# A change to a kernel

A Trainium2 kernel in raw Bass. Each change is traced through the code before it is run; then its result is given, and at the end why.

## The inputs

From the reference program:

~~~python
D_MODEL = 1024
BATCH = 1
SEQ = 1024
DEPTH = 2
DEC_BATCH = 8
DEC_SEQ = 1
PAST_LEN = 8192
PAGE_SIZE = 128
N_EVEN = (DEPTH + 1) // 2
N_ODD = DEPTH // 2
S5_WIDTH = D_MODEL // 2
S5_GROUP = 16
S5_GROUPS = S5_WIDTH // S5_GROUP
S5_STATE = 64
MLA_HEADS = 16
MLA_NOPE = 64
MLA_ROPE = 32
MLA_V = 64
MLA_Q_LORA = 384
MLA_KV_LORA = 256
MLA_THETA = 10000.0
MLA_SCALE = 1.0 / math.sqrt(MLA_NOPE + MLA_ROPE)
SWA_HEADS = 16
SWA_KV_HEADS = 4
SWA_HD = 64
SWA_GQ = SWA_HEADS // SWA_KV_HEADS
WINDOW = 128
ROT_DIM = SWA_HD // 4
ROPE_THETA = 500000.0
SWA_SCALE = 1.0 / math.sqrt(SWA_HD)
D_FF = 2816
CONV_W = 3
EPS = 1e-6
NEG = -1e30
Q_BLOCK = 128
EVEN_IN = S5_WIDTH + MLA_Q_LORA + MLA_KV_LORA + MLA_ROPE
EVEN_MIX = S5_WIDTH + MLA_HEADS * MLA_V
ODD_IN = (SWA_HEADS + 2 * SWA_KV_HEADS) * SWA_HD
ODD_MIX = SWA_HEADS * SWA_HD
kernel_name = 'hybrid_s5_mla_swa_convffn_step'
~~~

The reference program's inputs, by name, type and shape:

~~~text
x_prompt: float32 [1, 1024, 1024]
x_sample: float32 [8, 1, 1024]
page_table: int32 [8, 64]
state_s5_re: float32 [1, 8, 32, 64]
state_s5_im: float32 [1, 8, 32, 64]
cache_mla_ckv: float32 [1, 640, 128, 256]
cache_mla_krope: float32 [1, 640, 128, 32]
cache_swa_k: float32 [1, 8, 128, 4, 64]
cache_swa_v: float32 [1, 8, 128, 4, 64]
state_ffn_conv: float32 [2, 8, 2, 2816]
norm_mix: float32 [2, 1024]
norm_ffn: float32 [2, 1024]
final_norm: float32 [1024]
e_w_in: float32 [1, 1024, 1184]
e_s5_lam_re: float32 [1, 32, 64]
e_s5_lam_im: float32 [1, 32, 64]
e_s5_log_dt: float32 [1, 32]
e_s5_b_re: float32 [1, 32, 64, 16]
e_s5_b_im: float32 [1, 32, 64, 16]
e_s5_c_re: float32 [1, 32, 16, 64]
e_s5_c_im: float32 [1, 32, 16, 64]
e_s5_d: float32 [1, 512]
e_s5_w_glu: float32 [1, 512, 512]
e_s5_b_glu: float32 [1, 512]
e_q_norm: float32 [1, 384]
e_w_uq: float32 [1, 384, 16, 96]
e_kv_norm: float32 [1, 256]
e_w_uk: float32 [1, 256, 16, 64]
e_w_uv: float32 [1, 256, 16, 64]
e_w_out: float32 [1, 1536, 1024]
o_w_in: float32 [1, 1024, 1536]
o_sinks: float32 [1, 16]
o_w_out: float32 [1, 1024, 1024]
f_w_gate: float32 [2, 1024, 2816]
f_w_up: float32 [2, 1024, 2816]
f_conv_w: float32 [2, 3, 2816]
f_conv_b: float32 [2, 2816]
f_w_down: float32 [2, 2816, 1024]
~~~

## The kernel

This version passes the check below. Parts that the changes do not touch are left out, as marked.

~~~python
import math
from contextlib import ExitStack
import numpy as np
import concourse.bass as bass
from concourse import mybir
F32 = mybir.dt.float32
F32R = mybir.dt.float32r
I32 = mybir.dt.int32
ALU = mybir.AluOpType
ACT = mybir.ActivationFunctionType
AX = mybir.AxisListType.X
P = 128
D = 1024
KD = D // P
T = 1024
NS = 8
NT = T + NS
TT = NT // 3
QB = T // P
# ... lines 20 to 29 left out
NOPE, ROPE, DV = 64, 32, 64
# ... lines 31 to 35 left out
MLA_SCALE = 1.0 / float(np.sqrt(NOPE + ROPE))
# ... lines 37 to 40 left out
        self.eng, self.sem, self.n, self.local = eng, sem, start, 0
    def mark(self, ins):
        self.n = self.n + 1
        self.local += 1
        ins.then_inc(self.sem, 1)
    def settle(self):
        self.eng.wait_ge(self.sem, self.n)
    def link(self, ins):
        self.mark(ins)
        self.settle()
# ... lines 51 to 58 left out
        self.nc, self.ones = nc, ones
# ... lines 60 to 85 left out
    def products(self, pe, s, n, kc, x_hi, x_lo, before=()):
# ... lines 87 to 99 left out
def build(nc, A, O):
    with ExitStack() as outer:
        def scope(ctx):
            def sb(name, shape, dt=F32):
                return ctx.enter_context(nc.sbuf_tensor("sb_" + name, shape, dt))
            def ps(name, shape, dt=F32):
                return ctx.enter_context(nc.psum_tensor("ps_" + name, shape, dt))
            return sb, ps
        def sem(name):
            return outer.enter_context(nc.semaphore(name))
        osb, _ = scope(outer)
        const_in = sem("const_in")
        ones = osb("ones", [P, P])
        slabs = Slabs(nc, osb, sem, ones)
        ident = osb("ident", [P, P])
        swap16 = osb("swap16", [P, P])
# ... lines 116 to 125 left out
        dve_chain, act_chain, pool_chain = sem("dve_chain"), sem("act_chain"), sem("pool_chain")
        chain_at = {"dve": 0, "act": 0, "pool": 0}
        V = nc.vector
# ... lines 129 to 133 left out
            def _(sp):
                sp.dma_start(ident[:, :], A["ident"]).then_inc(const_in, 16)
                sp.dma_start(swap16[:, :], A["swap16"]).then_inc(const_in, 16)
                sp.dma_start(gains[:, :], A["gains"]).then_inc(const_in, 16)
                sp.dma_start(gq[:, :], A["gq"]).then_inc(const_in, 16)
                sp.wait_ge(const_in, CONST_LOADS * 16)
            @block.vector
            def _(dve):
                nc.vector.memset(ones[:, :], 1.0)
                nc.vector.memset(eps[:, :], EPS)
                for s in range(2):
                    dve.sem_inc(slabs.split_done[s], 1)
                    dve.sem_inc(slabs.mm_done[s], 1)
                    dve.sem_inc(slabs.free[s], 1)
        v3 = lambda ap: ap.rearrange("p (a b) -> p a b", a=3)
# ... lines 149 to 201 left out
        dtv, mag, mag4, zr, zi, den, am, v1, v2, lr, th, va = (vec[:, q, :] for q in range(12))
# ... lines 203 to 206 left out
        with ExitStack() as ctx:
# ... lines 208 to 224 left out
            with nc.Block() as block:
# ... lines 226 to 242 left out
                def _(pool):
                    with pool.Fori(0, 5) as i:
                        for s in range(2):
                            slabs.split(pool, s, i + n0, KD)
# ... lines 247 to 266 left out
                def _(act):
# ... lines 268 to 287 left out
                    for i, (r, width) in enumerate(((q_r, QL), (kv_r, KVL))):
                        for t in range(3):
                            act.wait_ge(lat_sum, 3 * i + t + 1)
                            nc.scalar.activation(r[:, thirds[t]], tot(t), ACT.Sqrt, scale=1.0 / width,
                                                 bias=eps[:, 0:1]).then_inc(lat_root, 1)
                @block.vector
                def _(dve):
# ... lines 295 to 323 left out
                    def double(j, n0, n1):
# ... lines 325 to 327 left out
                        c0, s0 = tab[:, 0, :, n0:n1], tab[:, 1, :, n0:n1]
# ... lines 329 to 340 left out
                    def scale(i, r, c0, cols, g0):
# ... lines 342 to 382 left out
        zsb, _ = scope(mid)
        mix5 = zsb("mix5", [P, 4, NT])
        with ExitStack() as ctx:
# ... lines 386 to 391 left out
            hh = late("s5_hh", [P, 2, 2, 4, NC5 + 4])
# ... lines 393 to 406 left out
            s_done, s_read, h_done = sem("s5_s_done"), sem("s5_s_read"), sem("s5_h_done")
# ... lines 408 to 410 left out
            with nc.Block() as block:
                @block.sync
                def _(sp):
                    for dst, src in ((bw[:, :, :, :], "s5_b"), (cw[:, :, :, :], "s5_c"),
                                     (dskip[:, :], "s5_d"), (h0[:, :, :, :], "s5_h0")):
                        sp.dma_start(dst, A[src]).then_inc(par_in, 16)
                    sp.wait_ge(hs_done, 1)
                    store(sp, O["s5_s"].rearrange("r p s n -> p r s n"), hs[:, :, :, :])
                    sp.wait_ge(fin_done, 1)
                    store(sp, O["s5_p"].rearrange("r p s -> p r s"), sp_out[:, :, :])
                    sp.wait_ge(out_sem, stores[0])
                @block.tensor
                def _(pe):
                    MM = nc.tensor.matmul
# ... lines 425 to 435 left out
                    for l in range(1, LC):
                        b0 = (0, 6, 4, 6)[l]
# ... lines 438 to 473 left out
                    def local(q):
                        b0 = 4 + 2 * (q % 2)
# ... lines 476 to 484 left out
                    def carried(q):
                        b0 = 4 + 2 * (q % 2)
# ... lines 487 to 514 left out
                def _(act):
# ... lines 516 to 521 left out
                    for l in range(1, LC):
                        b0 = (0, 6, 4, 6)[l]
# ... lines 524 to 526 left out
                    for q in range(4):
                        b0 = 4 + 2 * (q % 2)
# ... lines 529 to 537 left out
                def _(dve):
# ... lines 539 to 560 left out
                    pr, pi = (lambda e: pw[:, 0, e, :]), (lambda e: pw[:, 1, e, :])
# ... lines 562 to 578 left out
                    over = lambda ap, n: ap.unsqueeze(1).broadcast_to((P, n, NTILE5, 32))
# ... lines 580 to 611 left out
                    c0, c1 = over(czw[:, 0], 4), over(czw[:, 1], 4)
# ... lines 613 to 628 left out
                    for q in range(4):
# ... lines 630 to 632 left out
                        dve.wait_ge(s_done, q + 1)
# ... lines 634 to 665 left out
                        V.tensor_copy(last[:, :, 4 * q:4 * q + 4], hh[:, q % 2, :, :, NC5 + 3])
                    b8 = lambda v: v.unsqueeze(2).broadcast_to((P, NTILE5, NS))
                    for r, (zs, zo, a0, a1, op) in enumerate(((zr, zi, ar, ai, ALU.subtract), (zi, zr, ai, ar, ALU.add))):
# ... lines 669 to 674 left out
                        tt(hs[:, r], x8[:, 0], x8[:, 2], ALU.add)
                    ts(nhi[:, :, :], hs[:, 1], -1.0, None, ALU.mult)
                    dve.sem_inc(hs_done, 1)
                    for r, (a0, a1, op) in enumerate(((zr, zi, ALU.subtract), (zi, zr, ALU.add))):
                        V.tensor_tensor(v1, last[:, 0, :], a0, ALU.mult)
                        tt(v2, last[:, 1, :], a1, ALU.mult)
                        tt(sp_out[:, r, :], v1, v2, op)
                    dve.sem_inc(fin_done, 1)
                    chain_at["dve"] = ch.n
        with ExitStack() as ctx:
# ... lines 685 to 687 left out
            w_in, mm_done, gate_done = sem("glu_w_in"), sem("glu_mm_done"), sem("glu_gate_done")
            with nc.Block() as block:
                @block.sync
                def _(sp):
                    sp.dma_start(wg[:, :, :, :], A["s5_wglu"].rearrange("m p k c -> p m k c")).then_inc(w_in, 16)
                    sp.dma_start(bg[:, :], A["s5_bglu"]).then_inc(w_in, 16)
                @block.tensor
                def _(pe):
                    pe.wait_ge(w_in, 32)
                    for m in range(4):
                        if m >= 2:
                            pe.wait_ge(gate_done, m - 1)
                        for t in range(3):
                            for k in range(4):
                                last_mm = nc.tensor.matmul(out[:, m % 2, t, 0:TT], wg[:, m, k, :],
                                                           mix5[:, k, t * TT:(t + 1) * TT], start=k == 0, stop=k == 3)
                        last_mm.then_inc(mm_done, 1)
                @block.scalar
                def _(act):
                    act.wait_ge(w_in, 32)
                    for m in range(4):
                        act.wait_ge(mm_done, m + 1)
                        nc.scalar.activation(gate[:, m, :].rearrange("p (a b) -> p a b", a=3), out[:, m % 2, :, 0:TT],
                                             ACT.Sigmoid, bias=bg[:, m:m + 1]).then_inc(gate_done, 1)
                @block.vector
                def _(dve):
                    dve.wait_ge(mm_done, 4)
                    for m in range(4):
                        dve.wait_ge(gate_done, m + 1)
                        nc.vector.tensor_tensor(mix5[:, m, :], mix5[:, m, :], gate[:, m, :], ALU.mult)
        mixa = zsb("mixa", [P, 8, NT])
        qs = zsb("mla_qs", [NOPE + ROPE, H, NS])
        sel = zsb("dec_sel", [P, H])
        wukT = z[0:NOPE, 0:4, :].rearrange("p a t -> p (a t)")[:, 0:H * KVL].rearrange("p (h c) -> p h c", h=H)
        wuv = slabs.raw.rearrange("p s k m -> p s (k m)")
        dec_w_in, pages_in = sem("dec_w_in"), sem("dec_pages_in")
        rotary = ExitStack()
        outer.enter_context(rotary)
        rot = rotary.enter_context(nc.sbuf_tensor("sb_rot_mla", [P, 2, NT], F32))
        rot_in = sem("rot_in")
        HG, QK = 4, NOPE + ROPE
        with ExitStack() as ctx:
# ... lines 730 to 760 stand in the diff
                    sp.dma_start(mask[:, :, :], A["masks"]).then_inc(mask_in, 16)
                    sp.dma_start(rot[:, :, :], A["rot_mla"]).then_inc(rot_in, 16)
                    with sp.Fori(0, 4) as gi:
# ... lines 764 to 993 stand in the diff
        NCH, CP = 8, 8
        NQ = CP // 4
        SLOTS = 4
        CW = KVL + ROPE
        HP = 32
        with ExitStack() as ctx:
            sb, ps = scope(ctx)
            page_row = sb("dec_page_row", [1, NS * PAGES], I32)
            ql, qr4 = sb("dec_ql", [P, 2, NS, H]), sb("dec_qr4", [P, NS, H])
            qc, qd = sb("dec_qc", [P, 2, HP]), sb("dec_qd", [P, 4, HP])
            cn = sb("dec_cn", [P, 2, NS, H])
            ck = sb("dec_ck", [P, SLOTS, CP, CW])
            kr = sb("dec_kr", [P, 2, CP, ROPE])
            kT = sb("dec_kT", [P, NQ, P])
            cT = sb("dec_cT", [P, NQ, 2, 4, P])
            prob, probT = sb("dec_prob", [P, 2, NQ * P]), sb("dec_probT", [P, 2, NQ * P])
            m_all, l_all, o_all = sb("dec_m", [P, NS]), sb("dec_l", [P, NS]), sb("dec_o", [P, NS, KVL])
            cmax, mnew = sb("dec_cmax", [P, 1]), sb("dec_mnew", [P, 1])
            nbias, drop, decay, rs = (sb("dec_" + n, [P, 2]) for n in ("nbias", "drop", "decay", "rs"))
# ... lines 1013 to 1017 left out
            kr_done, q_ready, mx_done = sem("dec_kr_done"), sem("dec_q_ready"), sem("dec_mx")
            ta_ev, td_ev = sem("dec_ta_ev"), sem("dec_td_ev")
            s_done = sem("dec_s")
            p_done, pt_done, o_ev = sem("dec_p"), sem("dec_pt"), sem("dec_o_ev")
            pt_ev = sem("dec_pt_ev")
            pv_done = sem("dec_pv")
            t_done = sem("dec_t")
            batches = []
            for c in range(NCH):
                batches.append((c, None, 0))
                batches += [(c, q, half) for q in range(NQ) for half in range(2)]
            NB = len(batches)
            assert NB % 4 == 0
            index = batches.index
            V = nc.vector
            def previous(n, c, before):
                return (n, c - 1) if c else None if before is None else (before, NCH - 1)
            with nc.Block() as block:
                @block.sync
                def _(sp):
                    sp.dma_start(page_row[:, :], A["pages"].rearrange("(o n) p -> o (n p)", o=1)).then_inc(pages_in, 16)
                    sp.wait_ge(pages_in, 16)
                    with sp.Fori(0, NS) as n:
                        for c in range(NCH):
                            sp.wait_ge(pv_done, n * NCH + (c + 1))
                            _, numbers = nc.values_load_multi_w_load_instructions(
                                page_row[0:1, bass.ds(n * PAGES + c * CP, CP)], engines=[mybir.EngineType.SP],
                                min_val=0, max_val=POOL_PAGES - 1,
                                skip_runtime_bounds_check_because="page numbers name pages of the pool")
                            for pg, page in enumerate(numbers):
                                sp.dma_start(ck[:, c % SLOTS, pg, :], A["cache"][bass.ds(page, 1)].rearrange("a s c -> s (a c)")
                                             ).then_inc(page_in[(c % SLOTS) * NQ + pg // 4], 16)
                @block.tensor
                def _(pe):
                    MM = nc.tensor.matmul
                    pe.sem_inc(pv_done, 4)
# ... lines 1054 to 1071 left out
                    def turn(n, c, q):
                        if q is None:
                            pe.wait_ge(kr_done, n * NCH + (c + 1))
                        for half in range(1 if q is None else 2):
                            b = index((c, q, half))
                            pe.wait_ge([ta_ev, td_ev][b % 2], n * (NB // 2) + (b // 2 + 1))
# ... lines 1078 to 1081 left out
                            m.then_inc(t_done, 1)
                    def scores(n, c, q):
                        if q == 0:
                            b = index((c, None, 0))
                            pe.wait_ge([ta_ev, td_ev][b % 2], n * (NB // 2) + (b // 2 + 3))
# ... lines 1087 to 1089 left out
                        for half in range(2):
                            b = index((c, q, half))
                            pe.wait_ge([ta_ev, td_ev][b % 2], n * (NB // 2) + (b // 2 + 3))
# ... lines 1093 to 1098 left out
                        m.then_inc(s_done, 1)
# ... lines 1100 to 1105 left out
                    def values(n, c):
                        pe.wait_ge(pt_ev, n * NCH + (c + 2))
                        pe.wait_ge(o_ev, n * NCH + (c + 2))
                        for q in range(NQ):
                            for k in range(4):
                                m = MM(bank[HP * k:HP * (k + 1), 6, 0:KVL], probT[:, c % 2, q * P + HP * k:q * P + HP * (k + 1)],
                                       ck[:, c % SLOTS, 4 * q + k, 0:KVL], start=q == 0, stop=q == NQ - 1)
                        m.then_inc(pv_done, 1)
# ... lines 1114 to 1131 left out
                    nc.tensor.transpose(bank[0:NS, 7, 0:P], m_all[:, :], ident[:, :]).then_inc(pe_i, 1)
                    pe.wait_ge(dve_i, 4)
                    nc.tensor.transpose(bank[:, 5, 0:NS], top.rearrange("p a h -> p (a h)"), ident[0:NS, 0:NS]).then_inc(pe_i, 1)
# ... lines 1135 to 1148 left out
                def _(pool):
                    one = ones[:, 0:ROPE].unsqueeze(1).broadcast_to((P, CP, ROPE))
                    with pool.Fori(0, NS) as n:
                        for c in range(NCH):
                            for quad in range(NQ):
                                pool.wait_ge(page_in[(c % SLOTS) * NQ + quad], n * 128 + (c // SLOTS + 1) * 64)
                            pool.wait_ge(s_done, n * NCH * NQ + (c * NQ + 1))
                            nc.gpsimd.tensor_tensor(kr[:, c % 2], ck[:, c % SLOTS, :, KVL:CW], one, ALU.mult).then_inc(kr_done, 1)
                def read_out(eng, copy, n, parity, c, q, sem_ev):
                    for half in range(1 if q is None else 2):
# ... lines 1159 to 1161 left out
                        eng.wait_ge(t_done, n * NB + (b + 1))
                        eng.wait_ge(s_done, n * NCH * NQ + (c * NQ + (4 if q is None else q + 3)))
                        dst = kT[:, :, :] if q is None else cT[:, q, half, :, :]
                        copy(dst, bank[:, b % 4, 0:(NQ if q is None else 4) * P].rearrange("p (a b) -> p a b", b=P)).then_inc(sem_ev, 1)
                @block.scalar
                def _(act):
                    act.sem_inc(ta_ev, 2)
                    act.sem_inc(p_done, 2)
                    act.sem_inc(pt_ev, 1)
                    def exponential(n, c):
                        act.wait_ge(mx_done, n * NCH + (c + 1))
# ... lines 1173 to 1175 left out
                        nc.scalar.activation(prob[:, c % 2, :], bank[:, 4 + c % 2, 0:NQ * P], ACT.Exp, scale=MLA_SCALE,
                                             bias=nbias[:, k], accum_out=rs[:, k])
                        nc.scalar.activation(decay[:, k], drop[:, k], ACT.Exp, scale=MLA_SCALE).then_inc(p_done, 1)
                    def turned_probs(n, c):
                        act.wait_ge(pt_done, n * NCH + (c + 3))
                        act.wait_ge(pv_done, n * NCH + (c + 3))
# ... lines 1182 to 1201 left out
                def _(dve):
# ... lines 1203 to 1223 left out
                    def queries(n):
                        dve.wait_ge(s_done, n * NCH * NQ + 4)
                        V.tensor_copy(qc[:, :, 0:H], ql[:, :, bass.ds(n, 1), :].rearrange("p c o h -> p c (o h)"))
                        for j in range(4):
                            m = V.tensor_copy(qd[32 * j:32 * j + 32, j:j + 1, 0:H], qr4[32 * j:32 * j + 32, bass.ds(n, 1), :])
                        m.then_inc(q_ready, 1)
                    def maximum(n, c):
# ... lines 1231 to 1238 left out
                    def outputs(n, c):
# ... lines 1240 to 1302 left out
        def ffn_sp(sp, layer, n):
            sp.dma_start(taps[:, :, :], A["f_taps"][layer]).then_inc(ffn_small_in, 16)
            sp.dma_start(past[:, :, :, :], A["f_past"][layer]).then_inc(ffn_small_in, 16)
            c0 = 0
            for gs in GROUPS:
# ... lines 1308 to 1316 left out
                n, c0 = n + gs + KD // 2, c0 + gs
# ... lines 1318 to 1360 left out
        def ffn_dve(dve, ch, layer, n, x, last):
# ... lines 1362 to 1366 left out
            c0 = 0
            for grp, gs in enumerate(GROUPS):
# ... lines 1369 to 1414 left out
                n, c0 = n + KD // 2, c0 + gs
# ... lines 1416 to 1494 left out
                def _(pool):
                    out_pool(pool, 3, n_out)
                    ffn_pool(pool, n_ffn)
                    with pool.Fori(0, 6) as i:
                        for s in range(2):
                            slabs.split(pool, s, i + n_in, KD)
# ... lines 1501 to 1570 left out
        with ExitStack() as ctx:
# ... lines 1572 to 1597 left out
            UN = len(units)
# ... lines 1599 to 1693 left out
                    def turned(i, j):
                        act.wait_ge(t_done, i * 2 * UN + (2 * j + 5))
                        act.wait_ge(pv_done, i * UN + (j + 1))
                        nc.scalar.copy(probT[:, j % 2, 0, :], bank[:, 4, :]).then_inc(ta_ev, 1)
                    def outputs(i, j):
                        s, p, half = units[j]
                        c0 = 4 * p + 2 * half
                        act.wait_ge(pv_done, i * UN + (j + 3))
                        nc.scalar.copy(mix1[:, c0:c0 + 2, bass.ds(i * 2 * P + s * P, P)],
                                       bank[:, 6 + j % 2, 0:2 * P].rearrange("p (a q) -> p a q", a=2)).then_inc(o_ev, 1)
# ... lines 1704 to 1740 left out
                    def normalise(i, j):
                        q = j % 2
                        dve.wait_ge(exp_done, i * UN + (j + 3))
                        ch.link(V.tensor_tensor(den[:, q, :], rs[:, q, :], es[:, q, :], ALU.add))
                        ch.link(V.reciprocal(rinv[:, q, :], den[:, q, :]))
                        for a in range(4):
                            m = V.tensor_scalar(prob[:, q, a, :], prob[:, q, a, :], rinv[:, q, a:a + 1], None, ALU.mult)
                        m.then_inc(prob_done, 1)
                    def turned(i, j):
                        dve.wait_ge(t_done, i * 2 * UN + (2 * j + 6))
                        dve.wait_ge(pv_done, i * UN + (j + 1))
                        V.tensor_copy(probT[:, j % 2, 1, :], bank[:, 5, :]).then_inc(td_ev, 1)
# ... lines 1753 to 1784 left out
                def _(sp):
                    sp.dma_start(vc[:, :, :, :], A["swa_v"]).then_inc(in1, 16)
# ... lines 1787 to 1819 left out
                def _(act):
                    act.wait_ge(dv1, 4)
                    for buf in (s_sb, pn, es1):
                        m = nc.scalar.activation(buf[:, :], buf[:, :], ACT.Exp)
                    m.then_inc(ac1, 1)
# ... lines 1825 to 1892 left out
                def _(pool):
                    out_pool(pool, 2, n_out)
                    ffn_pool(pool, n_ffn)
# ... lines 1896 to 1906 left out
                def _(act):
                    out_parts(act, src1[0], 0, n_out)
                    out_parts(act, src1[1], 1, n_out)
                    out_norm_act(act, 3, n_out + 4, gain_of(3))
                    norm_roots(act, 3, tot, D)
                    ffn_act(act, 1, n_ffn)
                    out_norm_act(act, 4, n_end - 4, None)
                    norm_roots(act, 4, end, D)
# ... lines 1915 to 1942 left out
    half = width // 2
# ... lines 1944 to 2023 left out
    R = {k: np.asarray(r["out_" + k]) for k in outs}
# ... lines 2025 to 2038 left out
~~~

## The check

Each version is built for the chip and then run in the instruction-level simulator with its race detector on. The run must end, and the outputs must be finite and agree with the reference within bounds. A version can fail by a data race, a semaphore race, a deadlock, NaN or inf, wrong values, a read of memory that it has not written, or a refusal by the build. The simulator fills memory that was never written with NaN and refuses most reads of bytes that still belong to an earlier tile. The race detector takes semaphore waits and drains, with what follows from them, as order. Queue order serves between TensorE's matmuls and transposes, except in the row-tile case below; on another engine it does not order a compute instruction's write after an earlier compute instruction's read, whatever the distance. It also counts as data races, when nothing orders them, two engines on one PSUM bank and 32-partition quadrant, reads included; two matmuls from different row tiles of one tiling mode into one bank and quadrant; and two Pool instructions in which different Q7 cores both read or both write the same 16 partitions, the cores being counted from each operand's start partition. A wait on an engine's compute instruction covers its earlier compute instructions. Most reads of SBUF or PSUM bytes last written under another tensor's name are refused, padding included.

## Change 1, to the kernel above

~~~diff
--- before.py
+++ after.py
@@ -730,31 +730,36 @@
             sb, ps = scope(ctx)
             wq, wkv = sb("mla_wq", [P, 3, 3 * P]), sb("mla_wkv", [P, 2, 4 * P])
             qg, kg, vg = sb("mla_q", [QK, HG, NT]), sb("mla_k", [QK, HG, T]), sb("mla_v", [P, QB, HG * DV])
-            qraw, ra, rb = sb("mla_qraw", [P, NT]), sb("mla_ra", [P, NT]), sb("mla_rb", [P, NT])
+            qraw, ra, rb = sb("mla_qraw", [P, NT]), z[:, 0, :], z[:, 1, :]
             mask = sb("mla_mask", [P, 2, P])
-            prob, probT = sb("mla_prob", [P, 2, T]), sb("mla_probT", [P, 2, QB, P])
-            mx, nmx, rs, rinv = (sb("mla_" + n, [P, 4]) for n in ("mx", "nmx", "rs", "rinv"))
-            onat = sb("mla_onat", [P, 2, 2 * DV])
+            prob = [sb("mla_prob_s", [P, 2, 512]), sb("mla_prob_l", [P, 2, T])]
+            probT = [sb("mla_probT_s", [P, 2, 2, 4, P]), sb("mla_probT_l", [P, 2, 2, QB, P])]
+            mx, nmx = sb("mla_mx", [P, 4]), sb("mla_nmx", [P, 4])
+            rs, rinv, diag = sb("mla_rs", [P, 2, 4]), sb("mla_rinv", [P, 4]), sb("mla_diag", [P, 2, 2, P])
+            over = sb("mla_over", [P, 1, P])
             bank = ps("mla_bank", [P, 8, 512])
             w_in, mask_in, proj = sem("mla_w_in"), sem("mla_mask_in"), sem("mla_proj")
             act_ev, dve_ev, qs_done = sem("mla_act_ev"), sem("mla_dve_ev"), sem("mla_qs_done")
             s_done, mx_done, exp_done = sem("mla_s"), sem("mla_mx"), sem("mla_exp")
-            t_done, ta_ev, td_ev = sem("mla_t"), sem("mla_ta_ev"), sem("mla_td_ev")
+            t_done, t_ev, rinv_done, diag_done = sem("mla_t"), sem("mla_t_ev"), sem("mla_rinv"), sem("mla_diag")
             pv_done, o_done = sem("mla_pv"), sem("mla_o")
-            UNITS, NPROJ = 32, 10
-            units = [(hp, qb, hh) for hp in range(2) for qb in (0, 7, 1, 6, 2, 5, 3, 4) for hh in range(2)]
-            batches = []
-            for u in range(UNITS + 2):
-                if u < UNITS:
-                    batches += [(u, b0, min(4, units[u][1] + 1 - b0)) for b0 in range(0, units[u][1] + 1, 4)]
-                if u >= 3 and u % 2 == 1:
-                    batches.append((None, (u - 3) // 2, 1))
-            NB = len(batches)
-            assert NB % 2 == 0
-            of_pair = lambda pr: batches.index((None, pr, 1))
-            of_unit = lambda u: [b for b, (v, _, _) in enumerate(batches) if v == u]
-            v3 = lambda ap: ap.rearrange("p (a b) -> p a b", a=3)
-            v2 = lambda ap: ap.rearrange("p (a b) -> p a b", a=2)
+            UNITS, NPROJ, NB, NPAIR = 32, 9, 48, 16
+            swap_lanes = [q ^ 16 for q in range(32)]
+            def unit(u):
+                qd, big, hh = u // 4, u % 2, u // 2 % 2
+                qb = ((0, 7), (1, 6), (2, 5), (3, 4))[qd % 4][big]
+                return qd, big, hh, qb, 2 * (qd // 4) + hh
+            def batches(u):
+                qd, big, hh, qb, _ = unit(u)
+                b = 6 * qd + 3 * hh + big
+                return [(b + j, 4 * j, min(4, qb + 1 - 4 * j)) for j in range(1 + big)]
+            def score(u):
+                _, big, hh, qb, _ = unit(u)
+                s = bank[:, 2 * hh:2 * hh + 2, :].rearrange("p a b -> p (a b)") if big else bank[:, 4, :]
+                return s[:, 0:(qb + 1) * P]
+            last_of = lambda pr: 4 * (pr // 2) + 2 + pr % 2
+            split3 = lambda ap: ap.rearrange("p (a b) -> p a b", a=3)
+            split2 = lambda ap: ap.rearrange("p (a b) -> p a b", a=2)
             with nc.Block() as block:
                 @block.sync
                 def _(sp):
@@ -764,230 +769,204 @@
                         sp.wait_ge(proj, gi * NPROJ + 1)
                         sp.dma_start(wq[:, :, :], A["w_uq"][bass.ds(gi, 1)].rearrange("a p k c -> p (a k) c")).then_inc(w_in, 16)
                         sp.dma_start(wkv[:, :, :], A["w_ukv"][bass.ds(gi, 1)].rearrange("a p k c -> p (a k) c")).then_inc(w_in, 16)
+                    sp.wait_ge(dve_ev, 4 * 5)
                     sp.dma_start(wukT[:, :, :], A["w_ukT"]).then_inc(dec_w_in, 16)
                     sp.dma_start(wuv[:, :, :], A["w_uv"]).then_inc(dec_w_in, 16)
                     sp.dma_start(sel[:, :], A["sel"]).then_inc(dec_w_in, 16)
+                @block.gpsimd
+                def _(pool):
+                    with pool.Fori(0, 4) as gi:
+                        for pr in range(NPAIR):
+                            big = pr % 2
+                            pool.wait_ge(rinv_done, gi * NPAIR + (pr + 1))
+                            nc.gpsimd.tensor_tensor(diag[:, big], ident[:, :].unsqueeze(1).broadcast_to((P, 2, P)),
+                                                    rinv[:, 2 * big:2 * big + 2].unsqueeze(2).broadcast_to((P, 2, P)),
+                                                    ALU.mult).then_inc(diag_done, 1)
                 @block.tensor
                 def _(pe):
                     pe.sem_inc(proj, 1)
                     MM = nc.tensor.matmul
                     with pe.Fori(0, 4) as gi:
-                        pe.wait_ge(w_in, gi * 32 + 32)
-                        for e in (ta_ev, td_ev):
-                            pe.wait_ge(e, gi * (NB // 2) + 1)
-                        for tile, b0, (s, w) in ((0, 0, (None, 0)), (1, 3, (None, 0)), (2, 0, (act_ev, 1))):
-                            if s is not None:
-                                pe.wait_ge(s, gi * 5 + w)
+                        def queries(tile, b0):
                             for t in range(3):
                                 for k in range(3):
                                     m = MM(bank[:, b0 + t, 0:TT], wq[:, k, tile * P:(tile + 1) * P],
                                            z[:, 4 + k, t * TT:(t + 1) * TT], start=k == 0, stop=k == 2)
                             m.then_inc(proj, 1)
-                        def keys(tile):
+                        def keys(tile, b0):
                             for t in range(2):
                                 for k in range(2):
-                                    m = MM(bank[:, 3 + t, :], wkv[:, k, tile * P:(tile + 1) * P],
+                                    m = MM(bank[:, b0 + t, :], wkv[:, k, tile * P:(tile + 1) * P],
                                            z[:, 7 + k, t * 512:(t + 1) * 512], start=k == 0, stop=k == 1)
                             m.then_inc(proj, 1)
-                        pe.wait_ge(dve_ev, gi * 5 + 1)
-                        keys(0)
+                        pe.wait_ge(w_in, gi * 32 + 32)
+                        pe.wait_ge(exp_done, gi * UNITS + 1)
+                        queries(2, 0)
+                        pe.wait_ge(t_ev, gi * NB + 1)
+                        queries(0, 3)
+                        pe.wait_ge(act_ev, gi * 5 + 1)
+                        queries(1, 0)
+                        pe.wait_ge(o_done, gi * NPAIR + 1)
+                        keys(0, 6)
                         pe.wait_ge(act_ev, gi * 5 + 2)
-                        for t in range(3):
-                            m = MM(bank[:, t, 0:TT], swap16[:, :], qraw[:, t * TT:(t + 1) * TT], start=True, stop=True)
-                        m.then_inc(proj, 1)
-                        pe.wait_ge(dve_ev, gi * 5 + 2)
-                        keys(1)
-                        for v in range(4):
-                            if v == 0:
-                                pe.wait_ge(o_done, gi * UNITS + 1)
-                            elif v == 2:
-                                pe.wait_ge(dve_ev, gi * 5 + 4)
-                            elif v == 3:
-                                pe.wait_ge(act_ev, gi * 5 + 4)
+                        keys(1, 3)
+                        for v, b0 in enumerate((5, 6, 7, 0)):
+                            if v == 1:
+                                pe.wait_ge(dve_ev, gi * 5 + 3)
                             for half in range(2):
                                 tok = slice((2 * v + half) * P, (2 * v + half + 1) * P)
                                 for k in range(2):
-                                    m = MM(bank[:, 6 + v % 2, half * 256:half * 256 + 256], z[:, 7 + k, tok],
+                                    m = MM(bank[:, b0, half * 256:half * 256 + 256], z[:, 7 + k, tok],
                                            wkv[:, k, 2 * P:4 * P], start=k == 0, stop=k == 1)
                             m.then_inc(proj, 1)
-                        pe.wait_ge(act_ev, gi * 5 + 5)
-                        pe.wait_ge(dve_ev, gi * 5 + 5)
                         def scores(u):
-                            hp, qb, hh = units[u]
-                            h, n = 2 * hp + hh, (qb + 1) * P
-                            if u >= 2:
-                                pe.wait_ge(exp_done, gi * UNITS + (u - 1))
-                            for c0 in range(0, n, 512):
-                                c1 = min(n, c0 + 512)
-                                m = MM(bank[:, 2 * (u % 2) + c0 // 512, 0:c1 - c0], qg[:, h, qb * P:(qb + 1) * P],
-                                       kg[:, h, c0:c1], start=True, stop=True)
+                            qd, big, hh, qb, h = unit(u)
+                            if big and u >= 4:
+                                pe.wait_ge(exp_done, gi * UNITS + (u - 2))
+                            elif not big and u >= 2:
+                                pe.wait_ge(exp_done, gi * UNITS + u)
+                            for c0 in range(0, (qb + 1) * P, 512):
+                                c1 = min((qb + 1) * P, c0 + 512)
+                                m = MM(score(u)[:, c0:c1], qg[:, h, qb * P:(qb + 1) * P], kg[:, h, c0:c1], start=True, stop=True)
                             m.then_inc(s_done, 1)
                         def turn(u):
-                            pe.wait_ge(exp_done, gi * UNITS + (u + 1))
-                            for b in of_unit(u):
-                                _, b0, nb = batches[b]
+                            qd, big, hh, qb, h = unit(u)
+                            pe.wait_ge(exp_done, gi * UNITS + (u + 2))
+                            for b, b0, nb in batches(u):
                                 if b >= 2:
-                                    pe.wait_ge([ta_ev, td_ev][b % 2], gi * (NB // 2) + (b // 2 + 1))
+                                    pe.wait_ge(t_ev, gi * NB + b)
                                 for q in range(nb):
-                                    m = nc.tensor.transpose(bank[:, 4 + b % 2, q * P:(q + 1) * P],
-                                                            prob[:, u % 2, (b0 + q) * P:(b0 + q + 1) * P], ident[:, :])
+                                    m = nc.tensor.transpose(bank[:, 5 + b % 2, q * P:(q + 1) * P],
+                                                            prob[big][:, hh, (b0 + q) * P:(b0 + q + 1) * P], ident[:, :])
                                 m.then_inc(t_done, 1)
-                        def values(u):
-                            hp, qb, hh = units[u]
-                            h, pr = 2 * hp + hh, u // 2
-                            for b in of_unit(u):
-                                pe.wait_ge([ta_ev, td_ev][b % 2], gi * (NB // 2) + (b // 2 + 2))
-                            if u >= 2:
-                                pe.wait_ge(o_done, gi * UNITS + u)
+                        def values(pr):
+                            u = last_of(pr)
+                            qd, big, _, qb, h = unit(u)
+                            pe.wait_ge(t_ev, gi * NB + (batches(u)[-1][0] + 2))
+                            pe.wait_ge(o_done, gi * NPAIR + (pr + 1))
                             for kb in range(qb + 1):
-                                m = MM(bank[:, 6 + u % 2, 0:DV], probT[:, u % 2, kb, :], vg[:, kb, h * DV:(h + 1) * DV],
+                                for hh in range(2):
+                                    MM(bank[hh * DV:(hh + 1) * DV, 7, big * 256:big * 256 + P],
+                                       vg[:, kb, (h - 1 + hh) * DV:(h + hh) * DV], probT[big][:, qd % 2, hh, kb, :],
                                        start=kb == 0, stop=kb == qb)
+                            pe.wait_ge(diag_done, gi * NPAIR + (pr + 1))
+                            for hh in range(2):
+                                m = MM(bank[hh * DV:(hh + 1) * DV, 7, big * 256 + P:big * 256 + 2 * P], ones[:, 0:DV],
+                                       diag[:, big, hh, :], start=True, stop=True)
                             m.then_inc(pv_done, 1)
-                        def turn_out(pr):
-                            pe.wait_ge(o_done, gi * UNITS + (2 * pr + 3))
-                            b = of_pair(pr)
-                            pe.wait_ge([ta_ev, td_ev][b % 2], gi * (NB // 2) + (b // 2 + 1))
-                            nc.tensor.transpose(bank[:, 4 + b % 2, 0:P], onat[:, pr % 2, :],
-                                                ident[:, :]).then_inc(t_done, 1)
+                        pe.wait_ge(act_ev, gi * 5 + 3)
                         scores(0)
-                        for u in range(UNITS + 2):
-                            if u + 1 < UNITS:
-                                scores(u + 1)
-                            if 1 <= u <= UNITS:
-                                values(u - 1)
+                        pe.wait_ge(act_ev, gi * 5 + 5)
+                        scores(1)
+                        pe.wait_ge(dve_ev, gi * 5 + 5)
+                        for u in range(UNITS + 1):
+                            if u + 2 < UNITS:
+                                scores(u + 2)
                             if u < UNITS:
                                 turn(u)
-                            if u >= 3 and u % 2 == 1:
-                                turn_out((u - 3) // 2)
+                            if u >= 3 and u % 4 in (3, 0):
+                                values((u - 3) // 4 * 2 + (u % 4 == 0))
                 @block.scalar
                 def _(act):
-                    act.sem_inc(ta_ev, 1)
+                    act.sem_inc(exp_done, 1)
+                    act.sem_inc(t_ev, 1)
                     with act.Fori(0, 4) as gi:
                         act.wait_ge(proj, gi * NPROJ + 2)
+                        nc.scalar.copy(split3(qraw[:, :]), bank[:, 0:3, 0:TT]).then_inc(act_ev, 1)
+                        act.wait_ge(proj, gi * NPROJ + 3)
                         for hh in range(2):
-                            m = nc.scalar.copy(v3(qg[0:NOPE, hh, :]), bank[hh * NOPE:(hh + 1) * NOPE, 0:3, 0:TT])
+                            m = nc.scalar.copy(split3(qg[0:NOPE, hh, :]), bank[hh * NOPE:(hh + 1) * NOPE, 3:6, 0:TT])
                         m.then_inc(act_ev, 1)
-                        act.wait_ge(proj, gi * NPROJ + 4)
-                        nc.scalar.copy(v3(qraw[:, :]), bank[:, 0:3, 0:TT]).then_inc(act_ev, 1)
-                        act.wait_ge(proj, gi * NPROJ + 7)
+                        act.wait_ge(proj, gi * NPROJ + 6)
                         for hh in range(2):
-                            m = nc.scalar.copy(v2(kg[0:NOPE, 2 + hh, :]), bank[hh * NOPE:(hh + 1) * NOPE, 3:5, :])
+                            m = nc.scalar.copy(split2(kg[0:NOPE, 2 + hh, :]), bank[hh * NOPE:(hh + 1) * NOPE, 3:5, :])
                         m.then_inc(act_ev, 1)
-                        for v in (1, 3):
-                            act.wait_ge(proj, gi * NPROJ + (8 + v))
-                            nc.scalar.copy(vg[:, 2 * v:2 * v + 2, :], v2(bank[:, 7, :])).then_inc(act_ev, 1)
+                        for v, b0 in ((1, 6), (3, 0)):
+                            act.wait_ge(proj, gi * NPROJ + (7 + v))
+                            nc.scalar.copy(vg[:, 2 * v:2 * v + 2, :], split2(bank[:, b0, :])).then_inc(act_ev, 1)
                         def exponential(u):
-                            hp, qb, hh = units[u]
+                            qd, big, hh, qb, _ = unit(u)
                             act.wait_ge(mx_done, gi * UNITS + (u + 1))
-                            if u >= 2:
-                                act.wait_ge(t_done, gi * NB + (of_unit(u - 2)[-1] + 1))
-                            nc.scalar.activation(prob[:, u % 2, 0:(qb + 1) * P],
-                                                 bank[:, 2 * (u % 2):2 * (u % 2) + 2, :].rearrange("p a b -> p (a b)")[:, 0:(qb + 1) * P],
-                                                 ACT.Exp, scale=MLA_SCALE, bias=nmx[:, u % 4:u % 4 + 1],
-                                                 accum_out=rs[:, u % 4:u % 4 + 1]).then_inc(exp_done, 1)
+                            if u >= 4:
+                                act.wait_ge(t_done, gi * NB + (batches(u - 4)[-1][0] + 1))
+                            nc.scalar.activation(prob[big][:, hh, 0:(qb + 1) * P], score(u), ACT.Exp, scale=MLA_SCALE,
+                                                 bias=nmx[:, u % 4:u % 4 + 1],
+                                                 accum_out=rs[:, qd % 2, 2 * big + hh:2 * big + hh + 1]).then_inc(exp_done, 1)
                         def turned(u):
-                            for b in of_unit(u):
-                                if b % 2 == 0:
-                                    _, b0, nb = batches[b]
-                                    act.wait_ge(t_done, gi * NB + (b + 1))
-                                    if u >= 2:
-                                        act.wait_ge(pv_done, gi * UNITS + (u - 1))
-                                    nc.scalar.copy(probT[:, u % 2, b0:b0 + nb, :],
-                                                   bank[:, 4, 0:nb * P].rearrange("p (a b) -> p a b", b=P)).then_inc(ta_ev, 1)
-                        def outputs(pr):
-                            (hp, qb, _), b = units[2 * pr], of_pair(pr)
-                            if b % 2 == 0:
+                            qd, big, hh, qb, _ = unit(u)
+                            if qd >= 2:
+                                act.wait_ge(pv_done, gi * NPAIR + (2 * (qd - 2) + big + 1))
+                            for b, b0, nb in batches(u):
                                 act.wait_ge(t_done, gi * NB + (b + 1))
-                                nc.scalar.copy(mixa[:, bass.ds(gi * 2 + hp, 1), qb * P:(qb + 1) * P],
-                                               bank[:, 4:5, 0:P]).then_inc(ta_ev, 1)
+                                nc.scalar.copy(probT[big][:, qd % 2, hh, b0:b0 + nb, :],
+                                               bank[:, 5 + b % 2, 0:nb * P].rearrange("p (a b) -> p a b", b=P)).then_inc(t_ev, 1)
                         exponential(0)
-                        for u in range(UNITS + 2):
+                        for u in range(UNITS):
                             if u + 1 < UNITS:
                                 exponential(u + 1)
-                            if u < UNITS:
-                                turned(u)
-                            if u >= 3 and u % 2 == 1:
-                                outputs((u - 3) // 2)
+                            turned(u)
                 @block.vector
                 def _(dve):
                     ch = Chain(dve, dve_chain, chain_at["dve"])
-                    V = nc.vector
                     dve.sem_inc(o_done, 1)
-                    dve.sem_inc(td_ev, 1)
                     V.tensor_copy(kg[NOPE:QK, :, :], z[0:ROPE, 9, 0:T].unsqueeze(1).broadcast_to((ROPE, HG, T)))
                     dve.wait_ge(mask_in, 16)
                     dve.wait_ge(rot_in, 16)
                     n0 = ch.n
-                    PER = 1 + 3 * UNITS
+                    PER = 2 + 2 * UNITS + NPAIR
                     with dve.Fori(0, 4) as gi:
                         ch.n, ch.local = n0 + gi * PER, 0
-                        dve.wait_ge(proj, gi * NPROJ + 3)
-                        for hh in range(2):
-                            m = V.tensor_copy(v3(qg[0:NOPE, 2 + hh, :]), bank[hh * NOPE:(hh + 1) * NOPE, 3:6, 0:TT])
-                        m.then_inc(dve_ev, 1)
-                        dve.wait_ge(proj, gi * NPROJ + 5)
-                        for hh in range(2):
-                            m = V.tensor_copy(v2(kg[0:NOPE, hh, :]), bank[hh * NOPE:(hh + 1) * NOPE, 3:5, :])
-                        m.then_inc(dve_ev, 1)
-                        dve.wait_ge(act_ev, gi * 5 + 2)
-                        V.tensor_tensor(ra[:, :], qraw[:, :], rot[:, 0, :], ALU.mult)
-                        dve.wait_ge(proj, gi * NPROJ + 6)
-                        ch.link(V.tensor_tensor(v3(rb[:, :]), bank[:, 0:3, 0:TT], v3(rot[:, 1, :]), ALU.mult))
+                        dve.wait_ge(act_ev, gi * 5 + 1)
+                        ch.mark(V.stream_shuffle(rb, qraw[:, :], swap_lanes))
+                        V.tensor_tensor(ra, qraw[:, :], rot[:, 0, :], ALU.mult)
+                        ch.settle()
+                        ch.link(V.tensor_tensor(rb, rb, rot[:, 1, :], ALU.mult))
                         for h in range(HG):
                             r0 = slice(32 * h, 32 * h + 32)
                             m = V.tensor_tensor(qg[NOPE:QK, h, :], ra[r0, :], rb[r0, :], ALU.add)
                         m.then_inc(dve_ev, 1)
-                        for v in (0, 2):
-                            dve.wait_ge(proj, gi * NPROJ + (8 + v))
-                            V.tensor_copy(vg[:, 2 * v:2 * v + 2, :], v2(bank[:, 6, :])).then_inc(dve_ev, 1)
-                        dve.wait_ge(act_ev, gi * 5 + 1)
+                        dve.wait_ge(proj, gi * NPROJ + 4)
+                        for hh in range(2):
+                            m = V.tensor_copy(split3(qg[0:NOPE, 2 + hh, :]), bank[hh * NOPE:(hh + 1) * NOPE, 0:3, 0:TT])
+                        m.then_inc(dve_ev, 1)
+                        dve.wait_ge(proj, gi * NPROJ + 5)
+                        for hh in range(2):
+                            m = V.tensor_copy(split2(kg[0:NOPE, hh, :]), bank[hh * NOPE:(hh + 1) * NOPE, 6:8, :])
+                        m.then_inc(dve_ev, 1)
+                        for v, b0 in ((0, 5), (2, 7)):
+                            dve.wait_ge(proj, gi * NPROJ + (7 + v))
+                            V.tensor_copy(vg[:, 2 * v:2 * v + 2, :], split2(bank[:, b0, :])).then_inc(dve_ev, 1)
+                        def maximum(u):
+                            qd, big, hh, qb, _ = unit(u)
+                            s, c = score(u), slice(u % 4, u % 4 + 1)
+                            block_ = s[:, qb * P:(qb + 1) * P]
+                            dve.wait_ge(s_done, gi * UNITS + (u + 1))
+                            ch.link(V.tensor_tensor(block_, block_, mask[:, 1, :], ALU.add))
+                            ch.link(V.tensor_reduce(mx[:, c], s, AX, ALU.max))
+                            V.tensor_scalar(nmx[:, c], mx[:, c], -MLA_SCALE, None, ALU.mult).then_inc(mx_done, 1)
+                        def inverse(pr):
+                            big = pr % 2
+                            dve.wait_ge(exp_done, gi * UNITS + (last_of(pr) + 2))
+                            V.reciprocal(rinv[:, 2 * big:2 * big + 2],
+                                         rs[:, pr // 2 % 2, 2 * big:2 * big + 2]).then_inc(rinv_done, 1)
+                        def outputs(pr):
+                            qd, big, _, qb, _ = unit(last_of(pr))
+                            dve.wait_ge(pv_done, gi * NPAIR + (pr + 1))
+                            ch.link(V.tensor_copy(over[:, 0, :], bank[:, 7, big * 256 + P:big * 256 + 2 * P]))
+                            V.tensor_tensor(mixa[:, bass.ds(gi * 2 + qd // 4, 1), qb * P:(qb + 1) * P],
+                                            bank[:, 7:8, big * 256:big * 256 + P], over[:, :, :], ALU.mult).then_inc(o_done, 1)
+                        maximum(0)
+                        dve.wait_ge(act_ev, gi * 5 + 2)
                         dve.wait_ge(dve_ev, gi * 5 + 5)
                         V.tensor_copy(qs[:, bass.ds(gi * HG, HG), :], qg[:, :, T:NT]).then_inc(qs_done, 1)
-                        def maximum(u):
-                            hp, qb, hh = units[u]
-                            s = bank[:, 2 * (u % 2):2 * (u % 2) + 2, :].rearrange("p a b -> p (a b)")
-                            diag = s[:, qb * P:(qb + 1) * P]
-                            c = slice(u % 4, u % 4 + 1)
-                            dve.wait_ge(s_done, gi * UNITS + (u + 1))
-                            ch.link(V.tensor_tensor(diag, diag, mask[:, 1, :], ALU.add))
-                            ch.link(V.tensor_reduce(mx[:, c], s[:, 0:(qb + 1) * P], AX, ALU.max))
-                            V.tensor_scalar(nmx[:, c], mx[:, c], -MLA_SCALE, None, ALU.mult).then_inc(mx_done, 1)
-                        def normalise(u):
-                            hp, qb, hh = units[u]
-                            pr, c = u // 2, slice(u % 4, u % 4 + 1)
-                            dve.wait_ge(exp_done, gi * UNITS + (u + 1))
-                            ch.link(V.reciprocal(rinv[:, c], rs[:, c]))
-                            dve.wait_ge(pv_done, gi * UNITS + (u + 1))
-                            if pr >= 2:
-                                dve.wait_ge(t_done, gi * NB + (of_pair(pr - 2) + 1))
-                            V.tensor_scalar(onat[:, pr % 2, hh * DV:(hh + 1) * DV],
-                                            bank[:, 6 + u % 2, 0:DV],
-                                            rinv[:, c], None, ALU.mult).then_inc(o_done, 1)
-                        def turned(u):
-                            for b in of_unit(u):
-                                if b % 2 == 1:
-                                    _, b0, nb = batches[b]
-                                    dve.wait_ge(t_done, gi * NB + (b + 1))
-                                    if u >= 2:
-                                        dve.wait_ge(pv_done, gi * UNITS + (u - 1))
-                                    V.tensor_copy(probT[:, u % 2, b0:b0 + nb, :],
-                                                  bank[:, 5, 0:nb * P].rearrange("p (a b) -> p a b", b=P)).then_inc(td_ev, 1)
-                        def outputs(pr):
-                            (hp, qb, _), b = units[2 * pr], of_pair(pr)
-                            if b % 2 == 1:
-                                dve.wait_ge(t_done, gi * NB + (b + 1))
-                                V.tensor_copy(mixa[:, bass.ds(gi * 2 + hp, 1), qb * P:(qb + 1) * P],
-                                              bank[:, 5:6, 0:P]).then_inc(td_ev, 1)
-                        maximum(0)
+                        maximum(1)
                         for u in range(UNITS + 2):
-                            if u + 1 < UNITS:
-                                maximum(u + 1)
-                            if 1 <= u <= UNITS:
-                                normalise(u - 1)
-                            if u < UNITS:
-                                turned(u)
-                            if u >= 3 and u % 2 == 1:
-                                outputs((u - 3) // 2)
+                            if u >= 4 and u % 4 in (0, 1):
+                                outputs((u - 4) // 4 * 2 + u % 4)
+                            if u + 2 < UNITS:
+                                maximum(u + 2)
+                            if u < UNITS and u % 4 >= 2:
+                                inverse(u // 4 * 2 + u % 4 - 2)
                         assert ch.local == PER, ch.local
                     chain_at["dve"] = n0 + 4 * PER
         rotary.close()
~~~

### Trace

1. Hunk by hunk.
 - Buffers: `ra`, `rb` become `z[:, 0, :]` and `z[:, 1, :]`. `prob` and `probT` become lists (small, large). `rs` gains a parity, and `diag` and `over` are new. `onat` goes.
 - Names: `unit`, `batches`, `score` and `last_of` replace the tables. `ta_ev`/`td_ev` merge into `t_ev`; `rinv_done` and `diag_done` are new.
 - Sync: `sp.wait_ge(dve_ev, 4 * 5)` before the `wukT` load.
 - Pool: a new block building `diag`.
 - PE: projections in banks 0-2, 3-5, 0-2, 6-7, 3-4, then 5, 6, 7, 0. Scores use banks 0-3 (big) and 4 (small), turns 5/6, values 7.
 - ACT: all turned copies. DVE: `stream_shuffle`, inverse, scaled output.

2. Index maps. u=0..3 gives (small,hh0), (big,hh0), (small,hh1), (big,hh1). Batches: u0→0; u1→1,2; u2→3; u3→4,5; u31→46,47. They rise with u and total 48 = `NB`. `last_of(0)=2`, `last_of(1)=3`, `last_of(15)=31`. Small needs at most 4*128=512 columns, big 1024. All indices fit.

3. Projection counts. `proj` starts at 1; per trip q2→2, q0→3, q1→4, k0→5, k1→6, v→7..10, so 9 per trip. ACT waits 2, 3, 6, 8, 10; DVE waits 4, 5, 7, 9. Both match. `act_ev` and `dve_ev` each get 5 per trip.

4. Are projection banks free?
 - Banks 0-2 and the old scores: `exp_done >= gi*32+1`, that is, every earlier exp.
 - Banks 3-5: that plus `t_ev >= gi*48+1`.
 - q1 into 0-2: `act_ev` 1. k0 into 6,7: `o_done >= gi*16+1`, all outputs.
 - k1 into 3,4: `act_ev` 2. v0 into 5: the same copy. v1, v2, v3: `dve_ev` 3 covers banks 6,7 and the earlier read of 0-2.
 Every reuse has a wait.

5. Scores. u=0 writes bank 4 after `act_ev` 3 (k1 copied); u=1 writes 0,1 after `act_ev` 5. Small u=2 waits `exp_done` 2, which is exp(0). Big u=5 waits 3, which is exp(1), its bank's last user. u=31 waits 29, exp(27). Operands: `dve_ev` 3 was already waited at v==1, so rope, `qg` 2,3 and `kg` 0,1 are present; `act_ev` 3 gives the rest.

6. Turns. Batch b waits `t_ev >= b`; with the initial 1, that means batch b-2 has been copied. Batches 0 and 1 meet banks 5 and 6 after the v copies (`dve_ev` 5, `act_ev` 5). `turn(u)` waits `exp_done` u+2, which is exp(u). Overwriting `prob` at u>=4 waits `t_done` for u-4. `probT` at qd>=2 waits `pv_done` for the pair two quads earlier; in a new trip the `proj` wait covers earlier PE reads.

7. Bank 7 is shared by both `big` halves. Can DVE read it while PE writes the other half? `values(pr)` waits `o_done >= pr+1`, which with the seed of 1 means outputs(pr-1) finished. DVE reads after `pv_done`. PE and DVE alternate.

8. Do the interleaved hh groups clear one another? Per the Trainium skill's PSUM page, `first_mm` clears the bank on the quadrants written only. hh0 is partitions 0-63 and hh1 64-127, so they are independent. The `ones` matmul then clears bits in the same quadrants, but the value sums are finished and data is not cleared. Each has K=128, hence one row tile.

9. Mathematics. The output is `vg`ᵀ·`probT`, which is [d, query], already in `mixa` layout. `ones`ᵀ·diag gives rinv[query] on every partition. `V.tensor_copy(over...)` leaves PSUM first, so the multiply has one PSUM input. Head `h - 1 + hh` is right since `last_of` gives hh=1.

10. Pool. Broadcast SBUF operands, fp32, no PSUM, all at start partition 0. Does `diag[:, big]` get overwritten under a matmul? inverse(2q) comes after outputs(2q-2), which waited `pv_done`; the Pool instruction follows `rinv_done`. `rinv` reuse closes likewise, through `diag_done` inside `values`. `rs`: exp(u) waits `mx_done` for u, later on DVE than the inverse two quads before.

11. DVE same-engine hazards. `ch.mark` on the shuffle, then `ch.settle` before `rb` is multiplied in place; the link on that multiply covers `ra`. `over` is rewritten at u=33 directly after outputs(14) with no maximum between: `pv_done` 16 requires PE to have seen `o_done` 16, which is outputs(14)'s multiply. Ordered. `PER`: 2 + 64 + 16 matches the links.

12. Deadlock. PE u=0 scores(2) needs exp(0). At u=3 values(0) needs `diag_done` 1, from inverse(0), behind maximum(4), whose scores PE issued at u=2. At u=4 values(1) needs outputs(0), after inverse(1) and exp(3); turned(3) gives `t_ev` 7. PE u=32 issues values(15); DVE u=32,33 read 14 and 15. A middle trip, u=8: turned needs `pv_done` 1, long past. No cycle.

13. Alias of `z` rows 0,1. The old code loaded `wukT` over partitions 0-63 of rows 0-3 here without a DVE wait, so those were dead; in partitions 64-127 the rows' S5 use lies in earlier blocks. The new load waits `dve_ev` 20, after the last rope add. `z[:, 4..9]` is untouched. Same tensor name, so no name fault.

14. Shuffle. Lane q^16 in each 32 replaces `swap16`. Whether that matrix carries signs is left out; the name and the separate `rot[:, 1, :]` suggest none. VectorE page: fp32 shuffle runs at 1×.

15. Names. `V` is still bound at function level. `v2` no longer becomes a lambda; the visible later code rearranges explicitly, other lines are left out.

16. Space. Old changed tensors: 8256+8192+8192+64+1024=25728 bytes. New: 4096+8192+8192+16384+80+2048+512=39504. Growth is 13776. Slabs and the outer tensors are left out, so no total forms. With `z`, `mix5`, `mixa`, `rot` and the other known tensors the sum is large, so a refusal for space stays possible.

17. Weighing. No ordering or arithmetic fault was found. The riskiest new access is the DVE read of bank 7 against the next values, closed by `pe.wait_ge(o_done, gi * NPAIR + (pr + 1))`. The residual risk is SBUF space, then an unseen use of a name or a signed swap. The forecast is that it passes.

Verdict before the run: it passes the check (chance of passing: 69 in 100).

### Result

The version passed the check.

## Why change 1 passed

A near version failed with a data race:

~~~text
PsumBankConflict: PSUM bank conflict (core 0): DVE READ(ps_mla_bank) and the earlier PE WRITE(ps_mla_bank) both use PSUM bank 7, partitions 0-31, and nothing orders them: the earlier instruction is PE instruction #1289 and engine DVE is only synchronized with PE instructions through #1272.
Prior Instruction I-2407 :  PE Matmult out=[dt.float32@ps_mla_bank_set+3840:[[4096, 64], [1, 128]]] in=[dt.float32@sb_mla_probT_l_set+896:[[4096, 128], [1, 128]], dt.float32@sb_mla_v_set+1792:[[2048, 128], [1, 64]]] start_tensor_calc=False stop_tensor_calc=True tile_size=(128, 64) tile_position=(0, 0) 
[cut]
~~~

From that version to this one:

~~~diff
--- before.py
+++ after.py
@@ -844,5 +844,5 @@
                             qd, big, _, qb, h = unit(u)
                             pe.wait_ge(t_ev, gi * NB + (batches(u)[-1][0] + 2))
-                            pe.wait_ge(o_done, gi * NPAIR + max(pr, 1))
+                            pe.wait_ge(o_done, gi * NPAIR + (pr + 1))
                             for kb in range(qb + 1):
                                 for hh in range(2):
@@ -962,10 +962,10 @@
                         maximum(1)
                         for u in range(UNITS + 2):
+                            if u >= 4 and u % 4 in (0, 1):
+                                outputs((u - 4) // 4 * 2 + u % 4)
                             if u + 2 < UNITS:
                                 maximum(u + 2)
                             if u < UNITS and u % 4 >= 2:
                                 inverse(u // 4 * 2 + u % 4 - 2)
-                            if u >= 4 and u % 4 in (0, 1):
-                                outputs((u - 4) // 4 * 2 + u % 4)
                         assert ch.local == PER, ch.local
                     chain_at["dve"] = n0 + 4 * PER
~~~

The place most likely to break was PSUM bank 7, which now holds both output halves. `values(pr)` writes columns starting at `big * 256`, while `outputs(pr-1)` reads the other half of the same bank and the same partitions.

`pe.wait_ge(o_done, gi * NPAIR + (pr + 1))` keeps them apart. `o_done` is seeded with 1, so that count means `outputs(pr-1)` has completed; DVE in turn reads only after `pv_done` for its own pair.

The near version waited for `max(pr, 1)`. For pr=1 the seed alone meets that; for later pairs it covers only `outputs(pr-2)`, the last reader of the same half. Its message fits pr=1. The write is at 3840 = 7*512+256, the big half. The `probT_l` offset 896 is key block 7, and the `mla_v` offset 1792 = 7*256 is head 0. The DVE read is likely one in `outputs(0)`.

The deciding rule, in the check and on the PSUM page, is that two engines conflict per bank and quadrant even at disjoint columns. The near diff also moves `outputs` ahead of `maximum`. By the code, the old order neither causes this conflict nor blocks the stricter wait (not run).

On a chip. No chip run of this version is shown, and a pass in the simulator leaves that open.

The trace in hindsight. The forecast was right. Step 7 decided it: it asked about the shared bank 7 and closed it with the `pr+1` wait, which is the very line that the near version lacked. The counts recomputed agree: 9 `proj` increments, 48 batches, 82 for `PER`, `exp_done` 29 for u=31, `t_ev` 7 for pair 1, and 13776 bytes of growth. Steps 13 to 16 rested partly on left-out lines: the earlier use of `z`, the signs in `swap16`, later uses of `v2`, and the space total. The pass settles the space, name and sign doubts for this version.

To carry over. When two output regions are packed into one PSUM bank, check that the writer's wait covers the read of the neighbouring half as well as the last read of its own half, counting the semaphore's seed.
